# A change to a kernel

A Trainium2 kernel in Tile. Each change is traced through the code before it is run; then its result is given, and at the end why.

## The inputs

From the reference program:

~~~python
D_MODEL = 1024
BATCH = 1
SEQ = 512
DEPTH = 2
CHUNK = 64
N_A_LAYERS = DEPTH // 2
N_B_LAYERS = DEPTH - N_A_LAYERS
A_HEADS = 8
A_HEAD_K = 128
A_HEAD_V = 128
A_QK_WIDTH = A_HEADS * A_HEAD_K
A_V_WIDTH = A_HEADS * A_HEAD_V
A_CONV = 4
A_CONV_WIDTH = 2 * A_QK_WIDTH + A_V_WIDTH
A_IN_WIDTH = 2 * A_QK_WIDTH + 2 * A_V_WIDTH + 2 * A_HEADS
B_HEADS = 16
B_HEAD_DIM = 64
B_WIDTH = B_HEADS * B_HEAD_DIM
LEFT_CHUNKS = 8
BAND = (LEFT_CHUNKS + 1) * CHUNK
REL_CLIP = 256
FFN_DIM = 2816
FFN_CONV = 3
EPS = 1e-6
NEG_INF = -1e30
DEPTH_2 = 1
N_HEADS_SB = 8
HEAD_DIM_SB = 64
D_SB = N_HEADS_SB * HEAD_DIM_SB
N_GROUPS_SGU = 8
GROUP_DIM_SGU = 64
D_SGU = N_GROUPS_SGU * GROUP_DIM_SGU
SGU_CHUNK = 128
Q_BLOCK = 128
IN_WIDTHS = (D_SB, D_SB, D_SB, D_SB, D_SGU, D_SGU, D_SGU, D_MODEL, D_MODEL)
D_IN = 4 * D_SB + 3 * D_SGU + 2 * D_MODEL
_drawn_inputs = setup_inputs
def setup_inputs(seed=0):
    out = dict(first_inputs(seed))
    for name, value in second_inputs(seed + 1).items():
        if name != "x":
            out[name + "_2"] = value
    return out
def setup_inputs(seed=0):
    import zlib
    import numpy as np
    out = dict(_drawn_inputs(seed))
    spreads = {}
    factors = {'a_out_norm': 4.032,
     'kv_norm': 8.0,
     'b_norm': 8.0,
     'b_rel_bias': 5.647,
     'f_norm': 2.693,
     'f_conv_b': 5.509,
     'sgu_ln_g_2': 3.434,
     'sgu_ln_b_2': 3.077,
     'b_spatial_2': 2.938}
    for name, (base, spread) in spreads.items():
        noise = np.random.default_rng([zlib.crc32(name.encode()), seed]).standard_normal(out[name].shape)
        drawn = base * np.exp(spread * noise) if base else spread * noise
        out[name] = __import__('jax').numpy.asarray(drawn.astype(out[name].dtype))
    for name, factor in factors.items():
        out[name] = (out[name] * factor).astype(out[name].dtype)
    return out
~~~

## The kernel

This version passes the check below. Parts that the changes do not touch are left out, as marked.

~~~python
from contextlib import ExitStack
import numpy as np
import concourse.bass as bass
import concourse.tile as tile
from concourse import mybir
F32 = mybir.dt.float32
F32R = mybir.dt.float32r
I32 = mybir.dt.int32
AF = mybir.ActivationFunctionType
ALU = mybir.AluOpType
AX = mybir.AxisListType
P = 128
T = 512
D = 1024
KT = D // P
NC4 = T // P
EPS = 1e-6
NEG = -1e30
A_H = 8
B_H = 16
FF = 2816
FT = FF // P
_VECS = [
    ("a_norm", 8), ("kv_norm", 8), ("b_norm", 8), ("f_norm0", 8), ("f_norm1", 8), ("final_norm", 8),
    ("norm_g_2", 8), ("final_norm_g_2", 8), ("a_out_norm", 1), ("a_A_log", 1), ("a_dt_bias", 1),
    ("a_conv", 24 * 4), ("f_conv0", 44 * 3), ("f_conv1", 44 * 3), ("f_conv_b0", 44), ("f_conv_b1", 44),
]
VOFF = {}
_o = 0
for _n, _w in _VECS:
# ... lines 31 to 46 stand in the diff
        self.tc, self.nc, self.ins, self.out = tc, tc.nc, ins, out
    def weight_blocks(self, names):
        self.worder = list(names)
        self.wnext = 0
        self.wready = {}
    def want(self, key, ahead=2):
        i = self.windex[key]
        while self.wnext < len(self.worder) and self.wnext <= i + ahead:
            self.load_block(self.worder[self.wnext])
            self.wnext += 1
        return self.wready.pop(key)
    def load_block(self, key):
        nc = self.nc
        name, m, k0, nk = key
        src = self.ins[name][m][:, k0 * P:(k0 + nk) * P]
        raw = self.wraw.tile([P, KT * P], F32, tag="raw", name="raw")
        nc.sync.dma_start(out=raw[:, :nk * P], in_=src)
        hi = self.wsp.tile([P, KT * P], F32R, tag="whi", name="whi")
        lo = self.wsp.tile([P, KT * P], F32R, tag="wlo", name="wlo")
        nc.scalar.activation(hi[:, :nk * P], raw[:, :nk * P], AF.Copy)
        nc.vector.tensor_tensor(out=lo[:, :nk * P], in0=raw[:, :nk * P], in1=hi[:, :nk * P].bitcast(F32),
                                op=ALU.subtract)
        self.wready[key] = (hi, lo)
    def gemm(self, name, m, xs):
        nc = self.nc
        ps = self.psg.tile([P, T], F32, tag="g", name="psg")
        nk = len(xs)
        done = 0
        while done < nk:
            n = min(KT, nk - done)
            hi, lo = self.want((name, m, done, n))
            for k in range(n):
                xh, xl = xs[done + k]
                first, last = done + k == 0, done + k == nk - 1
                wh, wl = hi[:, k * P:(k + 1) * P], lo[:, k * P:(k + 1) * P]
                nc.tensor.matmul(ps, wh, xh, start=first, stop=False)
                nc.tensor.matmul(ps, wh, xl, start=False, stop=False)
                nc.tensor.matmul(ps, wl, xh, start=False, stop=last)
            done += n
        return ps
# ... lines 87 to 89 left out
    def rsqrt(self, y, a, t):
        nc = self.nc
        nc.vector.tensor_scalar(out=y.bitcast(I32), in0=a.bitcast(I32), scalar1=-0.5, scalar2=float(0x5f3759df),
                                op0=ALU.mult, op1=ALU.add)
        for _ in range(3):
            nc.vector.tensor_tensor(out=t, in0=y, in1=y, op=ALU.mult)
            nc.vector.scalar_tensor_tensor(out=t, in0=t, scalar=-0.5, in1=a, op0=ALU.mult, op1=ALU.mult)
            nc.vector.scalar_tensor_tensor(out=y, in0=t, scalar=1.5, in1=y, op0=ALU.add, op1=ALU.mult)
    def split(self, src, pool, tag="x", scale=None, bufs=None):
# ... lines 99 to 101 left out
        if scale is None:
            nc.scalar.activation(hi, src, AF.Copy)
            nc.vector.tensor_tensor(out=lo, in0=src, in1=hi.bitcast(F32), op=ALU.subtract)
        else:
            nc.scalar.activation(hi, src, AF.Copy, scale=scale)
            nc.vector.scalar_tensor_tensor(out=lo, in0=src, scalar=scale, in1=hi.bitcast(F32), op0=ALU.mult,
                                           op1=ALU.subtract)
        return hi, lo
    def token_sums(self, sq):
        nc = self.nc
        ps = self.pst.tile([P, T], F32, tag="t", name="pstat")
        for c in range(NC4):
            nc.tensor.matmul(ps[:, c:c + 1], sq[:, c * P:(c + 1) * P], self.ones[:, 0:1], start=True, stop=True)
        return ps[:, 0:NC4]
    def spread(self, col, dst=None):
        nc = self.nc
        ps = self.pst.tile([P, T], F32, tag="t", name="pspread")
        for c in range(NC4):
            dg = self.small.tile([P, P], F32, tag="diag", name="diag")
            nc.vector.tensor_scalar(out=dg, in0=self.ident, scalar1=col[:, c:c + 1], scalar2=None, op0=ALU.mult)
            nc.tensor.matmul(ps[:, c * P:(c + 1) * P], self.ones, dg, start=True, stop=True)
        if dst is None:
            dst = self.rpool.tile([P, T], F32, tag="rb", name="rb")
        nc.scalar.activation(dst, ps, AF.Copy)
        return dst
    def sumsq(self, hs, scales=None):
        nc = self.nc
        acc = None
        for k, h in enumerate(hs):
            sq = self.tmp.tile([P, T], F32, tag="sq", name="sq")
            if scales is None:
                nc.scalar.activation(sq, h, AF.Square)
            else:
                nc.scalar.activation(sq, h, AF.Square, scale=scales[:, k:k + 1])
            if acc is None:
                acc = sq
            else:
                nc.vector.tensor_tensor(out=sq, in0=sq, in1=acc, op=ALU.add)
                acc = sq
        return acc
    def inv_rms(self, acc):
        nc = self.nc
        ps = self.token_sums(acc)
        a = self.small.tile([P, NC4], F32, tag="st", name="st_a")
        y = self.small.tile([P, NC4], F32, tag="st", name="st_y")
        t = self.small.tile([P, NC4], F32, tag="st", name="st_t")
        nc.vector.tensor_scalar(out=a, in0=ps, scalar1=1.0 / D, scalar2=EPS, op0=ALU.mult, op1=ALU.add)
        self.rsqrt(y, a, t)
        return y
    def norm_split(self, hs, g, pool=None):
        return [self.split(h, pool or self.xp, scale=g[:, k:k + 1]) for k, h in enumerate(hs)]
    def setup(self, ctx):
        tc, nc = self.tc, self.nc
        en = ctx.enter_context
        self.const = en(tc.tile_pool(name="const", bufs=1))
        self.hp = en(tc.tile_pool(name="hp", bufs=KT))
        self.wraw = en(tc.tile_pool(name="wraw", bufs=3))
        self.wsp = en(tc.tile_pool(name="wsp", bufs=3))
        self.xp = en(tc.tile_pool(name="xp", bufs=2 * KT))
        self.rpool = en(tc.tile_pool(name="rpool", bufs=2))
        self.small = en(tc.tile_pool(name="small", bufs=6))
        self.tmp = en(tc.tile_pool(name="tmp", bufs=2))
        self.dram = en(tc.tile_pool(name="dram", bufs=1, space=bass.MemoryType.DRAM))
        self.psg = en(tc.tile_pool(name="psg", bufs=3, space=bass.MemoryType.PSUM))
        self.pst = en(tc.tile_pool(name="pst", bufs=5, space=bass.MemoryType.PSUM))
        self.h = [self.load_x(k) for k in range(KT)]
        self.vecs = self.const.tile([P, NVEC], F32, tag="vecs", name="vecs")
        nc.scalar.dma_start(out=self.vecs, in_=self.ins["vecs"])
        cst = self.const.tile([P, 2 * P], F32, tag="cst", name="cst")
        nc.scalar.dma_start(out=cst, in_=self.ins["cst"][:, 0:2 * P])
        self.ident, self.ones = cst[:, 0:P], cst[:, P:2 * P]
    def load_x(self, k):
        t = self.hp.tile([P, T], F32, tag="h", name="h")
        self.nc.sync.dma_start(out=t, in_=self.ins["xT"][k])
        return t
    def chunks(self, t):
        return t.rearrange("p (c i) -> p c i", c=NC4)
    def bc4(self, m):
        return m.unsqueeze(1).to_broadcast([P, NC4, P])
    def conv(self, x, w, taps, out, bias=None):
        nc = self.nc
        wl = w[:, taps - 1:taps]
        if bias is None:
            nc.scalar.activation(out, x, AF.Copy, scale=wl)
        else:
            nc.scalar.activation(out, x, AF.Identity, scale=wl, bias=bias)
        for s in range(1, taps):
            nc.vector.scalar_tensor_tensor(out=out[:, s:], in0=x[:, :T - s], scalar=w[:, taps - 1 - s:taps - s],
                                           in1=out[:, s:], op0=ALU.mult, op1=ALU.add)
    def silu_half(self, out, y, tag="th"):
        nc = self.nc
        th = self.tmp.tile([P, T], F32, tag="th", name="th")
        nc.scalar.activation(th, y, AF.Tanh)
        nc.vector.scalar_tensor_tensor(out=out, in0=th, scalar=1.0, in1=y, op0=ALU.add, op1=ALU.mult)
    def layer_a(self):
# ... lines 197 to 211 stand in the diff
            rb = self.spread(r)
# ... lines 213 to 232 stand in the diff
            nc.vector.tensor_scalar(out=a1, in0=a0, scalar1=1.0, scalar2=None, op0=ALU.add)
            nc.scalar.activation(a3, a1, AF.Ln)
            nc.vector.tensor_scalar(out=a1, in0=a1, scalar1=1.0, scalar2=None, op0=ALU.subtract)
            nc.vector.tensor_scalar(out=a2, in0=a1, scalar1=0.0, scalar2=None, op0=ALU.is_equal)
            nc.vector.tensor_tensor(out=a1, in0=a1, in1=a2, op=ALU.add)
            nc.vector.reciprocal(a1, a1)
            nc.vector.tensor_tensor(out=a3, in0=a3, in1=a1, op=ALU.mult)
            nc.vector.tensor_tensor(out=a3, in0=a3, in1=a2, op=ALU.add)
            nc.vector.tensor_tensor(out=a3, in0=a3, in1=a0, op=ALU.mult)
            nc.vector.scalar_tensor_tensor(out=a3, in0=x, scalar=0.0, in1=a3, op0=ALU.max, op1=ALU.add)
# ... lines 243 to 325 stand in the diff
                nc.vector.tensor_tensor(out=tm, in0=tb[:, 0:m + 1, m:m + 1].to_broadcast([P, m + 1, n]),
                                        in1=ub[:, m:m + 1, m + 1:32].to_broadcast([P, m + 1, n]), op=ALU.mult)
                nc.vector.tensor_tensor(out=tb[:, 0:m + 1, m + 1:32], in0=tb[:, 0:m + 1, m + 1:32], in1=tm,
# ... lines 329 to 463 stand in the diff
            for m in range(KT):
                ps = self.gemm("w_a_out", m, ys)
                self.residual(m, ps)
    def residual(self, m, ps):
        nc = self.nc
        nc.vector.tensor_tensor(out=self.h[m], in0=self.h[m], in1=ps, op=ALU.add)
    def ffn(self, layer):
        tc, nc = self.tc, self.nc
        h = self.h
        with ExitStack() as ctx:
            en = ctx.enter_context
            act = en(tc.tile_pool(name=f"f_act{layer}", bufs=2 * FT))
            ft = en(tc.tile_pool(name=f"f_tmp{layer}", bufs=2))
            cc = en(tc.tile_pool(name=f"f_c{layer}", bufs=1))
            xs = self.norm_split(h, self.vec(f"f_norm{layer}", 0, 8))
            rb = self.spread(self.inv_rms(self.sumsq(h)))
            cw, cb = self.vec(f"f_conv{layer}", 0, 132), self.vec(f"f_conv_b{layer}", 0, 44)
            gw = cc.tile([P, 66], F32, tag="gw", name="gw")
            gb = cc.tile([P, 22], F32, tag="gb", name="gbias")
            nc.vector.tensor_scalar(out=gw, in0=cw[:, :66], scalar1=0.5, scalar2=None, op0=ALU.mult)
            nc.vector.tensor_scalar(out=gb, in0=cb[:, :22], scalar1=0.5, scalar2=None, op0=ALU.mult)
            acts = []
            for f in range(FT):
                ys = []
                for half, w, b, o in ((0, gw, gb, 0), (1, cw, cb, 22)):
                    ps = self.gemm(f"w_up{layer}", f + 22 * half, xs)
                    xr = ft.tile([P, T], F32, tag="xr", name="fxr")
                    nc.vector.tensor_tensor(out=xr, in0=ps, in1=rb, op=ALU.mult)
                    y = ft.tile([P, T], F32, tag=f"y{half}", name="fy")
                    self.conv(xr, w[:, (f + o) * 3:(f + o) * 3 + 3], 3, y, bias=b[:, f + o:f + o + 1])
                    ys.append(y)
                gy, vy = ys
                self.silu_half(gy, gy)
                nc.vector.tensor_tensor(out=gy, in0=gy, in1=vy, op=ALU.mult)
                acts.append(self.split(gy, act, tag="act"))
            for m in range(KT):
                ps = self.gemm(f"w_down{layer}", m, acts)
# ... lines 501 to 506 left out
    def layer_b(self):
        tc, nc = self.tc, self.nc
        h = self.h
        with ExitStack() as ctx:
            en = ctx.enter_context
            px = en(tc.tile_pool(name="b_x", bufs=2 * KT))
            pp = en(tc.tile_pool(name="b_p", bufs=2))
# ... lines 514 to 517 left out
            for pr in range(B_H // 2):
                kT = pp.tile([P, T], F32, tag="k", name="bk")
                ps = self.gemm("w_kv", pr, xk)
                nc.vector.tensor_tensor(out=kT, in0=ps, in1=rb, op=ALU.mult)
                qT = pp.tile([P, T], F32, tag="q", name="bq")
                ps = self.gemm("w_q", pr, xq)
                nc.vector.scalar_tensor_tensor(out=qT, in0=ps, scalar=0.125, in1=rb, op0=ALU.mult, op1=ALU.mult)
                vT = pp.tile([P, T], F32, tag="v", name="bv")
                ps = self.gemm("w_kv", 8 + pr, xk)
# ... lines 527 to 529 left out
                for hh in range(2):
                    hs = slice(64 * hh, 64 * hh + 64)
                    head = 2 * pr + hh
                    rel = self.ins["rel"]
# ... lines 534 to 537 left out
                    for qt in range(NC4):
                        n = (qt + 1) * P
                        pss = self.pst.tile([P, T], F32, tag="t", name="pss")
                        nc.tensor.matmul(pss[:, :n], qT[hs, qt * P:qt * P + P], kT[hs, :n], start=True, stop=True)
                        pe = pp.tile([P, T], F32, tag="pe", name="pe", bufs=4)
                        mx = self.small.tile([P, 1], F32, tag="mx", name="mx")
                        nc.vector.tensor_tensor_reduce(out=pe[:, :n], in0=pss[:, :n], in1=strip[:, :n][:, ::-1],
                                                       scale=-1.0, scalar=3.0e38, op0=ALU.add, op1=ALU.min,
                                                       accum_out=mx)
# ... lines 547 to 564 left out
        ps = self.pst.tile([P, T], F32, tag="t", name="ptok")
# ... lines 566 to 582 left out
    def block2(self):
        tc, nc = self.tc, self.nc
        h = self.h
        with ExitStack() as ctx:
            en = ctx.enter_context
            pp = en(tc.tile_pool(name="c_p", bufs=2))
            cc = en(tc.tile_pool(name="c_c", bufs=1))
# ... lines 590 to 592 left out
            xs = self.norm_split(h, g12)
            r1 = self.inv_rms(self.sumsq(h))
            s2 = self.token_sums(self.sumsq(h, g1))
            a = self.small.tile([P, NC4], F32, tag="st", name="r2a")
            r2 = self.small.tile([P, NC4], F32, tag="st", name="r2")
            t = self.small.tile([P, NC4], F32, tag="st", name="r2t")
# ... lines 599 to 623 left out
            nc.gpsimd.affine_select(out=mdiag, in_=mdiag, pattern=[[-1, P]], base=0, channel_multiplier=1,
                                    compare_op=ALU.is_gt, fill=NEG)
            def project(i, tag, scale=None, bufs=2):
                ps = self.gemm("w_in2", i, xs)
                t = pp.tile([P, T], F32, tag=tag, name=tag, bufs=bufs)
                if scale is None:
                    nc.vector.tensor_tensor(out=t, in0=ps, in1=rb, op=ALU.mult)
                else:
                    nc.vector.scalar_tensor_tensor(out=t, in0=ps, scalar=scale, in1=rb, op0=ALU.mult, op1=ALU.mult)
                return t
            ya = []
            for pr in range(4):
# ... lines 636 to 640 left out
                for hh in range(2):
                    hs = slice(64 * hh, 64 * hh + 64)
                    pt4 = pp.tile([P, NC4, T], F32, tag="pt4", name="pt4c", bufs=2)
                    for qt in range(NC4):
# ... lines 645 to 655 left out
                        nc.vector.tensor_tensor_scan(out=cp[:, :n][:, ::-1], data0=keep[:, :n][:, ::-1],
                                                     data1=zero.to_broadcast([P, n]), initial=1.0, op0=ALU.mult,
# ... lines 658 to 667 left out
            def gelu2(i):
                x = project(i, "sg", bufs=17)
                x2 = self.tmp.tile([P, T], F32, tag="sq", name="x2")
# ... lines 671 to 674 left out
                nc.vector.scalar_tensor_tensor(out=x, in0=x2, scalar=1.0, in1=x, op0=ALU.add, op1=ALU.mult)
                return x
            vs = [gelu2(20 + i) for i in range(4)]
            pmix = [None] * 4
            mixed = [pp.tile([P, T], F32, tag="mx", name="mixed", bufs=4) for _ in range(4)]
            for c in range(NC4):
                pv = self.pst.tile([P, T], F32, tag="t", name="pvt")
                for i in range(4):
                    nc.tensor.transpose(pv[:, i * P:(i + 1) * P], vs[i][:, c * P:(c + 1) * P], self.ident)
                vt = pp.tile([P, T], F32, tag="vt", name="cvt", bufs=1)
                nc.scalar.activation(vt, pv, AF.Copy)
                v3 = vt.rearrange("p (g c) -> p g c", g=8)
                mu = self.small.tile([P, 8], F32, tag="ln", name="mu")
                nc.vector.tensor_reduce(out=mu, in_=v3, op=ALU.add, axis=AX.X)
                nc.vector.tensor_scalar(out=mu, in0=mu, scalar1=1.0 / 64, scalar2=None, op0=ALU.mult)
                nc.vector.tensor_tensor(out=v3, in0=v3, in1=mu.unsqueeze(2).to_broadcast([P, 8, 64]),
                                        op=ALU.subtract)
                sq = self.tmp.tile([P, T], F32, tag="sq", name="lnsq")
                nc.scalar.activation(sq, vt, AF.Square)
                va = self.small.tile([P, 8], F32, tag="ln", name="va")
                nc.vector.tensor_reduce(out=va, in_=sq.rearrange("p (g c) -> p g c", g=8), op=ALU.add, axis=AX.X)
                nc.vector.tensor_scalar(out=va, in0=va, scalar1=1.0 / 64, scalar2=4 * EPS, op0=ALU.mult, op1=ALU.add)
                rs = self.small.tile([P, 8], F32, tag="ln", name="rs")
                rt = self.small.tile([P, 8], F32, tag="ln", name="rst")
                self.rsqrt(rs, va, rt)
                nc.vector.tensor_tensor(out=v3, in0=v3, in1=rs.unsqueeze(2).to_broadcast([P, 8, 64]), op=ALU.mult)
                nc.vector.tensor_tensor(out=vt, in0=vt, in1=lng, op=ALU.mult)
                nc.vector.tensor_tensor(out=vt, in0=vt, in1=lnb, op=ALU.add)
                pm = self.pst.tile([P, T], F32, tag="t", name="pm")
                for i in range(4):
                    for gg in range(2):
                        gi = 2 * i + gg
                        nc.tensor.matmul(pm[64 * gg:64 * gg + 64, i * P:(i + 1) * P], vt[:, gi * 64:gi * 64 + 64],
                                         wsp[:, gi, :], start=True, stop=True)
                for i in range(4):
                    nc.vector.tensor_tensor(out=mixed[i][:, c * P:(c + 1) * P], in0=pm[:, i * P:(i + 1) * P],
                                            in1=bsp[:, i, :], op=ALU.add)
# ... lines 712 to 716 left out
            for lst, base in ((ya, 12), (mixed, 24)):
                for i in range(4):
                    z = project(base + i, "sg", 0.5, bufs=17)
# ... lines 720 to 722 left out
            for i in range(16):
                s = project(28 + i, "sg", bufs=17)
                nc.scalar.activation(s, s, AF.Sigmoid)
                sg.append(s)
# ... lines 727 to 729 left out
            for m in range(KT):
                pa = self.gemm("w_up_a", m, xa)
                nc.vector.tensor_tensor(out=sg[m], in0=sg[m], in1=pa, op=ALU.mult)
                pb = self.gemm("w_up_b", m, xb)
                nc.vector.tensor_tensor(out=sg[8 + m], in0=sg[8 + m], in1=pb, op=ALU.mult)
                nc.vector.tensor_tensor(out=sg[m], in0=sg[m], in1=sg[8 + m], op=ALU.add)
                mg.append(self.split(sg[m], pp, tag="sg", bufs=17))
            for m in range(KT):
                ps = self.gemm("w_out2", m, mg)
                self.residual(m, ps)
    def finish(self):
        nc = self.nc
        rb = self.spread(self.inv_rms(self.sumsq(self.h)))
        g = self.vec("final_norm_g_2", 0, 8)
        for k in range(KT):
            o = self.tmp.tile([P, T], F32, tag="sq", name="fin")
            nc.vector.scalar_tensor_tensor(out=o, in0=self.h[k], scalar=g[:, k:k + 1], in1=rb, op0=ALU.mult,
                                           op1=ALU.mult)
            nc.sync.dma_start(out=self.out[k], in_=o)
    def run(self, phases="A0B1C"):
        order = []
        up = lambda l: [(f"w_up{l}", f + 22 * s, 0, 8) for f in range(FT) for s in range(2)] + [
            (f"w_down{l}", m, k, n) for m in range(KT) for k, n in ((0, 8), (8, 8), (16, 6))]
        for ph in phases:
# ... lines 754 to 761 stand in the diff
            elif ph == "B":
                for pr in range(8):
                    order += [("w_kv", pr, 0, 8), ("w_q", pr, 0, 8), ("w_kv", 8 + pr, 0, 8)]
                order += [("w_b_out", m, 0, 8) for m in range(8)]
            elif ph == "C":
                for pr in range(4):
                    order += [("w_in2", 4 + pr, 0, 8), ("w_in2", pr, 0, 8), ("w_in2", 8 + pr, 0, 8)]
                order += [("w_in2", i, 0, 8) for i in list(range(20, 24)) + list(range(16, 20)) + list(range(12, 16))
                          + list(range(24, 28)) + list(range(28, 44))]
                for m in range(8):
                    order += [("w_up_a", m, 0, 4), ("w_up_b", m, 0, 4)]
                order += [("w_out2", m, 0, 8) for m in range(8)]
        self.weight_blocks(order)
        self.windex = {k: i for i, k in enumerate(order)}
        with ExitStack() as ctx:
            self.setup(ctx)
            for ph in phases:
# ... lines 779 to 782 left out
                elif ph == "C":
                    self.block2()
                    self.finish()
                else:
                    self.ffn(int(ph))
            if phases[-1] != "C":
                for k in range(KT):
                    self.nc.sync.dma_start(out=self.out[k], in_=self.h[k])
def _tiles(w):
    k, m = w.shape
    return np.ascontiguousarray(w.reshape(k // P, P, m // P, P).transpose(2, 1, 0, 3)).reshape(m // P, P, k)
def _cols(v, taps=None):
    if taps is None:
        return v.reshape(-1, P).T
    return v.reshape(taps, -1, P).transpose(2, 1, 0).reshape(P, -1)
def layout(i):
    g = {k: np.asarray(v) for k, v in i.items()}
    d = {}
    d["xT"] = np.ascontiguousarray(g["x"][0].T).reshape(KT, P, T)
    vecs = np.zeros((P, NVEC), np.float32)
# ... lines 803 to 822 left out
    d["cst"] = host_consts()
    wa = g["a_w_in"][0]
    d["w_a_in"] = _tiles(wa[:, :4096])
    ba = np.zeros((D, P), np.float32)
    ba[:, 0:8] = wa[:, 4096:4104]
    ba[:, 32:40] = wa[:, 4104:4112]
    d["w_ba"] = _tiles(ba)
# ... lines 830 to 833 left out
    idx = np.clip(np.arange(640) - 127, -256, 256) + 256
    d["rel"] = np.ascontiguousarray(g["b_rel_bias"][0][:, idx])
# ... lines 836 to 838 left out
    d["w_sp"] = np.ascontiguousarray(g["w_spatial_2"][0].transpose(2, 0, 1))
# ... lines 840 to 860 left out
~~~

## The check

Each version is built for the chip and then run in the instruction-level simulator with its race detector on. The run must end, and the outputs must be finite and agree with the reference within bounds. A version can fail by a data race, a semaphore race, a deadlock, NaN or inf, wrong values, a read of memory that it has not written, or a refusal by the build. The simulator fills memory that was never written with NaN and refuses most reads of bytes that still belong to an earlier tile. Tile gives a tile its slot at its first write; tiles of one tag take their slots in the order in which the code first writes them, while other ready work may be reordered; a deadlock over slots is found when the kernel is built. The race detector takes semaphore waits and drains, with what follows from them, as order. Queue order serves between TensorE's matmuls and transposes, except in the row-tile case below; on another engine it does not order a compute instruction's write after an earlier compute instruction's read, whatever the distance. It also counts as data races, when nothing orders them, two engines on one PSUM bank and 32-partition quadrant, reads included; two matmuls from different row tiles of one tiling mode into one bank and quadrant; and two Pool instructions in which different Q7 cores both read or both write the same 16 partitions, the cores being counted from each operand's start partition. A wait on an engine's compute instruction covers its earlier compute instructions. Most reads of SBUF or PSUM bytes last written under another tensor's name are refused, padding included.

## Change 1, to the kernel above

~~~diff
--- before.py
+++ after.py
@@ -31,16 +31,12 @@
     VOFF[_n] = (_o, _w)
     _o += _w
 NVEC = _o
-CW = 5 * P + T
+CW = 2 * P + T
 def host_consts():
     c = np.zeros((P, CW), np.float32)
     c[:, 0:P] = np.eye(P)
     c[:, P:2 * P] = 1.0
-    j, i = np.arange(P)[:, None], np.arange(P)[None, :]
-    c[:, 2 * P:3 * P] = (j <= i)
-    c[:, 3 * P:4 * P] = (j // 64 == i // 64) & (j // 32 < i // 32)
-    c[:, 4 * P:5 * P] = (j // 64 < i // 64)
-    c[:, 5 * P:] = (np.arange(T) % P != 0)[None, :]
+    c[:, 2 * P:] = (np.arange(T) % P != 0)[None, :]
     return c
 class Kernel:
     def __init__(self, tc, ins, out):
@@ -197,15 +193,17 @@
         tc, nc = self.tc, self.nc
         h = self.h
         vec = self.vec
+        cs_ = [slice(c * P, (c + 1) * P) for c in range(NC4)]
         with ExitStack() as ctx:
             en = ctx.enter_context
             pq = en(tc.tile_pool(name="a_p", bufs=1))
             ptmp = en(tc.tile_pool(name="a_tmp", bufs=2))
             col = en(tc.tile_pool(name="a_col", bufs=1))
-            cst = col.tile([P, CW - 2 * P], F32, tag="acst", name="acst")
-            nc.scalar.dma_start(out=cst, in_=self.ins["cst"][:, 2 * P:])
-            self.causal, self.m32, self.m64 = cst[:, 0:P], cst[:, P:2 * P], cst[:, 2 * P:3 * P]
-            self.chunkm = cst[:, 3 * P:]
+            def big(tag, bufs, pool=pq):
+                t = pool.tile([P, T], F32, tag=tag, name=tag, bufs=bufs)
+                return t
+            chunkm = col.tile([P, T], F32, tag="chunkm", name="chunkm")
+            nc.scalar.dma_start(out=chunkm, in_=self.ins["cst"][:, 2 * P:])
             g = vec("a_norm", 0, 8)
             xs = self.norm_split(h, g)
             r = self.inv_rms(self.sumsq(h))
@@ -213,20 +211,16 @@
             cw = col.tile([P, 24 * 4], F32, tag="cw", name="cw")
             nc.vector.tensor_scalar(out=cw, in0=vec("a_conv", 0, 96), scalar1=0.5, scalar2=None, op0=ALU.mult)
             ps = self.gemm("w_ba", 0, xs)
-            ba = ptmp.tile([P, T], F32, tag="kg", bufs=2, name="ba")
+            ba, cmp_ = big("dt", 3, ptmp), big("dt", 3, ptmp)
+            u0, u1, u2, u3 = big("rr", 2, ptmp), big("rr", 2, ptmp), big("rt", 2, ptmp), big("rt", 2, ptmp)
             nc.vector.tensor_tensor(out=ba[:40], in0=ps[:40], in1=rb[:40], op=ALU.mult)
-            cmp_ = ptmp.tile([P, T], F32, tag="ke", bufs=2, name="cmp")
             nc.gpsimd.memset(cmp_, 0.0)
-            u0 = ptmp.tile([P, T], F32, tag="rr", bufs=2, name="u0")
             nc.scalar.activation(u0[:8], ba[:8], AF.Exp, scale=-1.0)
             nc.vector.tensor_scalar(out=u0[:8], in0=u0[:8], scalar1=1.0, scalar2=None, op0=ALU.add)
             nc.vector.reciprocal(cmp_[:8], u0[:8])
             s_ = slice(32, 40)
             x = ba[s_]
             nc.vector.tensor_scalar(out=x, in0=x, scalar1=vec("a_dt_bias")[s_], scalar2=None, op0=ALU.add)
-            u1 = ptmp.tile([P, T], F32, tag="rt", bufs=1, name="u1")
-            u2 = ptmp.tile([P, T], F32, tag="ux", bufs=1, name="u2")
-            u3 = ptmp.tile([P, T], F32, tag="qt", bufs=1, name="u3")
             a0, a1, a2, a3 = u0[s_], u1[s_], u2[s_], u3[s_]
             nc.vector.scalar_tensor_tensor(out=a0, in0=x, scalar=-1.0, in1=x, op0=ALU.mult, op1=ALU.min)
             nc.scalar.activation(a0, a0, AF.Exp)
@@ -243,83 +237,87 @@
             na = col.tile([P, 1], F32, tag="na", name="na")
             nc.scalar.activation(na[s_], vec("a_A_log")[s_], AF.Exp)
             nc.vector.tensor_scalar(out=a3, in0=a3, scalar1=na[s_], scalar2=-1.0, op0=ALU.mult, op1=ALU.mult)
-            nc.vector.tensor_tensor_scan(out=cmp_[s_], data0=self.chunkm[s_], data1=a3, initial=0.0, op0=ALU.mult,
+            nc.vector.tensor_tensor_scan(out=cmp_[s_], data0=chunkm[s_], data1=a3, initial=0.0, op0=ALU.mult,
                                          op1=ALU.add)
             gd = self.dram.tile([A_H, T], F32, tag="gd", name="gd")
             nc.scalar.dma_start(out=gd, in_=cmp_[s_])
             pc = self.pst.tile([P, T], F32, tag="t", name="pc")
-            for c in range(NC4):
-                nc.tensor.transpose(pc[:, c * P:(c + 1) * P], cmp_[:, c * P:(c + 1) * P], self.ident)
-            beta = col.tile([P, A_H, NC4], F32, tag="beta", name="beta")
-            gcol = col.tile([P, A_H, NC4], F32, tag="gcol", name="gcol")
+            for cs in cs_:
+                nc.tensor.transpose(pc[:, cs], cmp_[:, cs], self.ident)
+            def ctile(name):
+                t = col.tile([P, A_H, NC4], F32, tag=name, name=name)
+                return t
+            beta, gcol, ngcol, glast, ssq, rk, nk, brk, kend, egl, tt = [ctile(n) for n in (
+                "beta", "gcol", "ngcol", "glast", "ssq", "rk", "nk", "brk", "kend", "egl", "ctmp")]
             pcv = pc.rearrange("p (c h) -> p h c", c=NC4)
             nc.vector.tensor_copy(beta, pcv[:, 0:8, :])
             nc.vector.tensor_copy(gcol, pcv[:, 32:40, :])
-            glast = col.tile([P, A_H, NC4], F32, tag="glast", name="glast")
-            ssq = col.tile([P, A_H, NC4], F32, tag="ssq", name="ssq")
-            def decay(hd):
-                gb = ptmp.tile([P, T], F32, tag="gb", name="gb", bufs=2)
+            nc.vector.tensor_scalar(out=ngcol, in0=gcol, scalar1=-1.0, scalar2=None, op0=ALU.mult)
+            def decay(hd, on_act):
+                gb = big("gb", 2, ptmp)
                 nc.scalar.dma_start(out=gb, in_=gd[hd:hd + 1, :].to_broadcast([P, T]))
-                dt = ptmp.tile([P, T], F32, tag="dt", name="dt")
-                for c in range(NC4):
-                    cs = slice(c * P, (c + 1) * P)
-                    nc.vector.tensor_scalar(out=dt[:, cs], in0=gb[:, cs], scalar1=gcol[:, hd, c:c + 1], scalar2=0.0,
-                                            op0=ALU.subtract, op1=ALU.min)
-                nc.scalar.activation(dt, dt, AF.Exp)
+                dt = big("dt", 3, ptmp)
+                for c, cs in enumerate(cs_):
+                    if on_act:
+                        nc.scalar.activation(dt[:, cs], gb[:, cs], AF.Relu, scale=-1.0, bias=gcol[:, hd, c:c + 1])
+                    else:
+                        nc.vector.tensor_scalar(out=dt[:, cs], in0=gb[:, cs], scalar1=ngcol[:, hd, c:c + 1],
+                                                scalar2=0.0, op0=ALU.add, op1=ALU.min)
+                nc.scalar.activation(dt, dt, AF.Exp, scale=-1.0 if on_act else 1.0)
                 return gb, dt
             def project(i, tag, bufs, pool=pq):
                 ps = self.gemm("w_a_in", i, xs)
-                xr = ptmp.tile([P, T], F32, tag="xr", name="xr")
+                xr = big("xr", 2, ptmp)
                 nc.vector.tensor_tensor(out=xr, in0=ps, in1=rb, op=ALU.mult)
-                y = pool.tile([P, T], F32, tag=tag, name=tag, bufs=bufs)
+                y = big(tag, bufs, pool)
                 self.conv(xr, cw[:, i * 4:(i + 1) * 4], 4, y)
                 self.silu_half(y, y)
                 return y
             ks, us = [], []
             for hd in range(A_H):
-                k = project(8 + hd, "k", 8)
+                k = project(8 + hd, "k", 10)
                 ks.append(k)
-                gb, dt = decay(hd)
+                gb, dt = decay(hd, True)
                 pg = self.pst.tile([P, T], F32, tag="t", name="pg")
-                for c in range(NC4):
-                    cs = slice(c * P, (c + 1) * P)
+                for cs in cs_:
                     nc.tensor.matmul(pg[:, cs], k[:, cs], k[:, cs], start=True, stop=True)
-                u = pq.tile([P, T], F32, tag="u", name="u", bufs=9)
+                u = big("u", 9)
                 nc.vector.tensor_tensor(out=u, in0=dt, in1=pg, op=ALU.mult)
                 us.append(u)
-                nc.vector.tensor_copy(glast[:, hd, :], gb[:, P - 1::P])
+                nc.gpsimd.tensor_scalar(out=glast[:, hd, :], in0=gb[:, P - 1::P], scalar1=1.0, scalar2=0.0,
+                                        op0=ALU.mult, op1=ALU.add)
                 dg = self.tmp.tile([P, T], F32, tag="sq", name="dg")
-                nc.vector.tensor_tensor(out=self.chunks(dg), in0=self.chunks(u), in1=self.bc4(self.ident), op=ALU.mult)
+                nc.gpsimd.affine_select(out=self.chunks(dg), in_=self.chunks(u), pattern=[[0, NC4], [1, P]], base=0,
+                                        channel_multiplier=-1, compare_op=ALU.is_equal, fill=0.0)
                 nc.vector.tensor_reduce(out=ssq[:, hd, :], in_=self.chunks(dg), op=ALU.add, axis=AX.X)
-            def ctile(name):
-                t = col.tile([P, A_H, NC4], F32, tag=name, name=name)
-                return t
             nc.vector.tensor_scalar(out=ssq, in0=ssq, scalar1=EPS, scalar2=None, op0=ALU.add)
-            rk, nk, brk, keg, kend, egl, tt = [ctile(n) for n in ("rk", "nk", "brk", "keg", "kend", "egl", "ctmp")]
             self.rsqrt(rk, ssq, tt)
-            nc.vector.tensor_tensor(out=nk, in0=ssq, in1=rk, op=ALU.mult)
             nc.vector.tensor_tensor(out=tt, in0=rk, in1=rk, op=ALU.mult)
             nc.vector.tensor_tensor(out=brk, in0=tt, in1=beta, op=ALU.mult)
+            nc.vector.tensor_tensor(out=nk, in0=ssq, in1=rk, op=ALU.mult)
             nc.vector.tensor_tensor(out=tt, in0=glast, in1=gcol, op=ALU.subtract)
             nc.scalar.activation(kend, tt, AF.Exp)
             nc.scalar.activation(egl, glast, AF.Exp)
-            nc.scalar.activation(keg, gcol, AF.Exp)
             s1 = self.dram.tile([A_H, NC4, 4, 32, 32], F32, tag="s1", name="s1")
             for hd in range(A_H):
                 u = us[hd]
-                for c in range(NC4):
-                    cs = slice(c * P, (c + 1) * P)
-                    nc.vector.tensor_scalar(out=u[:, cs], in0=u[:, cs], scalar1=brk[:, hd, c:c + 1], scalar2=None,
-                                            op0=ALU.mult)
+                for c, cs in enumerate(cs_):
+                    if hd % 2:
+                        nc.scalar.activation(u[:, cs], u[:, cs], AF.Copy, scale=brk[:, hd, c:c + 1])
+                    else:
+                        nc.vector.tensor_scalar(out=u[:, cs], in0=u[:, cs], scalar1=brk[:, hd, c:c + 1], scalar2=None,
+                                                op0=ALU.mult)
                 for b in range(4):
                     nc.scalar.dma_start(out=s1[hd, :, b].rearrange("c j i -> j c i"),
                                         in_=self.chunks(u)[32 * b:32 * b + 32, :, 32 * b:32 * b + 32])
-            ub = pq.tile([P, 32, 32], F32, tag="ub", name="ub", bufs=1)
+            ubt = pq.tile([P, 2, T], F32, tag="kv", name="ubt", bufs=3)
+            tbt = pq.tile([P, 2, T], F32, tag="kv", name="tbt", bufs=3)
+            ub = ubt.rearrange("p a (b i) -> p (a b) i", i=32)
+            tb = tbt.rearrange("p a (b i) -> p (a b) i", i=32)
             nc.scalar.dma_start(out=ub, in_=s1.rearrange("h c b j i -> (h c b) j i"))
-            tb = pq.tile([P, 32, 32], F32, tag="tb", name="tb", bufs=1)
             tx = pq.tile([P, 256], F32, tag="tx", name="tx", bufs=1)
-            nc.gpsimd.memset(tb, 0.0)
-            nc.gpsimd.memset(tb.rearrange("p a b -> p (a b)")[:, 0::33], 1.0)
+            nc.gpsimd.memset(tbt, 0.0)
+            nc.gpsimd.memset(tbt.rearrange("p a b -> p (a b)")[:, 0::33], 1.0)
             for m in range(31):
                 n = 31 - m
                 tm = tx[:, 0:(m + 1) * n].rearrange("p (a b) -> p a b", b=n)
@@ -329,135 +327,143 @@
                                         op=ALU.subtract)
             s2 = self.dram.tile([A_H, NC4, 4, 32, 32], F32, tag="s2", name="s2")
             nc.scalar.dma_start(out=s2.rearrange("h c b j i -> (h c b) j i"), in_=tb)
+            x32, x64 = big("x32", 1), big("x64", 1)
+            nc.gpsimd.memset(x32, 0.0)
+            nc.gpsimd.memset(x64, 0.0)
             def inverse(hd):
-                u = us[hd]
-                rr = ptmp.tile([P, T], F32, tag="rr", bufs=2, name="rr")
+                u = self.chunks(us[hd])
+                v32, v64 = self.chunks(x32), self.chunks(x64)
+                rr = big("rr", 2, ptmp)
                 nc.gpsimd.memset(rr, 0.0)
                 for b in range(4):
                     nc.scalar.dma_start(out=self.chunks(rr)[32 * b:32 * b + 32, :, 32 * b:32 * b + 32],
                                         in_=s2[hd, :, b].rearrange("c j i -> j c i"))
-                rt = ptmp.tile([P, T], F32, tag="rt", bufs=1, name="rt")
+                for b in (0, 64):
+                    nc.vector.tensor_copy(v32[b:b + 32, :, b + 32:b + 64], u[b:b + 32, :, b + 32:b + 64])
+                nc.scalar.activation(v64[0:64, :, 64:P], u[0:64, :, 64:P], AF.Copy)
+                rt = big("rt", 2, ptmp)
                 nc.vector.transpose(rt, rr)
-                for lev, mask in enumerate((self.m32, self.m64)):
-                    x = ptmp.tile([P, T], F32, tag="ux", bufs=1, name="ux")
-                    nc.vector.tensor_tensor(out=self.chunks(x), in0=self.chunks(u), in1=self.bc4(mask), op=ALU.mult)
+                for lev, xx in enumerate((x32, x64)):
                     pq1 = self.pst.tile([P, T], F32, tag="t", name="pq1")
-                    for c in range(NC4):
-                        cs = slice(c * P, (c + 1) * P)
-                        nc.tensor.matmul(pq1[:, cs], x[:, cs], rt[:, cs], start=True, stop=True)
-                    qt = ptmp.tile([P, T], F32, tag="qt", bufs=1, name="qt")
+                    for cs in cs_:
+                        nc.tensor.matmul(pq1[:, cs], xx[:, cs], rt[:, cs], start=True, stop=True)
+                    qt = big("qt", 1, ptmp)
                     nc.scalar.activation(qt, pq1, AF.Copy)
                     pr = self.pst.tile([P, T], F32, tag="t", name="pr")
-                    for c in range(NC4):
-                        cs = slice(c * P, (c + 1) * P)
+                    for cs in cs_:
                         nc.tensor.matmul(pr[:, cs], qt[:, cs], rr[:, cs], start=True, stop=True)
                     if lev == 0:
                         pt = self.pst.tile([P, T], F32, tag="t", name="pt")
-                        for c in range(NC4):
-                            cs = slice(c * P, (c + 1) * P)
+                        for cs in cs_:
                             nc.tensor.matmul(pt[:, cs], rr[:, cs], qt[:, cs], start=True, stop=True)
                         nc.vector.tensor_tensor(out=rt, in0=rt, in1=pt, op=ALU.subtract)
                         nc.vector.tensor_tensor(out=rr, in0=rr, in1=pr, op=ALU.subtract)
                     else:
-                        ti = pq.tile([P, T], F32, tag="u", name="ti", bufs=9)
+                        ti = big("u", 9)
                         nc.vector.tensor_tensor(out=ti, in0=rr, in1=pr, op=ALU.subtract)
                 return ti
-            qs, vs = [], []
-            for hd in range(A_H):
-                qs.append(project(hd, "q", 8))
-                vs.append(project(16 + hd, "h", KT, self.hp))
-            zw = []
-            ys = []
-            for hd in range(A_H):
-                ti = inverse(hd)
+            qs, vs = {}, {}
+            def qv(hd):
+                qs[hd] = project(hd, "q", 6)
+                vs[hd] = project(16 + hd, "h", KT, self.hp)
+            def prep(hd):
                 k, q, v = ks[hd], qs[hd], vs[hd]
-                gb, dt = decay(hd)
+                gb, at = decay(hd, False)
                 pa = self.pst.tile([P, T], F32, tag="t", name="pa")
-                for c in range(NC4):
-                    cs = slice(c * P, (c + 1) * P)
+                for cs in cs_:
                     nc.tensor.matmul(pa[:, cs], k[:, cs], q[:, cs], start=True, stop=True)
-                at = ptmp.tile([P, T], F32, tag="at", bufs=1, name="at")
-                nc.vector.tensor_tensor(out=self.chunks(dt), in0=self.chunks(dt), in1=self.bc4(self.causal),
-                                        op=ALU.mult)
-                nc.vector.tensor_tensor(out=at, in0=dt, in1=pa, op=ALU.mult)
-                pqt = self.pst.tile([P, T], F32, tag="t", name="pqt")
-                for c in range(NC4):
-                    cs = slice(c * P, (c + 1) * P)
-                    nc.tensor.transpose(pqt[:, cs], q[:, cs], self.ident)
-                sqq = self.small.tile([P, NC4], F32, tag="st", name="sqq")
-                junk = self.tmp.tile([P, T], F32, tag="sq", name="junk")
-                for c in range(NC4):
-                    cs = slice(c * P, (c + 1) * P)
-                    nc.scalar.activation(junk[:, cs], pqt[:, cs], AF.Square, accum_out=sqq[:, c:c + 1])
+                nc.vector.tensor_tensor(out=at, in0=at, in1=pa, op=ALU.mult)
+                nc.gpsimd.affine_select(out=self.chunks(at), in_=self.chunks(at), pattern=[[0, NC4], [1, P]], base=0,
+                                        channel_multiplier=-1, compare_op=ALU.is_ge, fill=0.0)
                 pk = self.pst.tile([P, T], F32, tag="t", name="pk")
+                for cs in cs_:
+                    nc.tensor.transpose(pk[:, cs], k[:, cs], self.ident)
                 pv = self.pst.tile([P, T], F32, tag="t", name="pv")
-                for c in range(NC4):
-                    cs = slice(c * P, (c + 1) * P)
-                    nc.tensor.transpose(pk[:, cs], k[:, cs], self.ident)
+                for cs in cs_:
                     nc.tensor.transpose(pv[:, cs], v[:, cs], self.ident)
-                kg = ptmp.tile([P, T], F32, tag="kg", bufs=2, name="kg")
-                ke = ptmp.tile([P, T], F32, tag="ke", bufs=2, name="ke")
-                vt = ptmp.tile([P, T], F32, tag="vt", bufs=1, name="vt")
-                for c in range(NC4):
-                    cs = slice(c * P, (c + 1) * P)
-                    nc.scalar.activation(kg[:, cs], pk[:, cs], AF.Copy, scale=keg[:, hd, c:c + 1])
+                kv = pq.tile([P, 2, T], F32, tag="kv", name="kv", bufs=3)
+                ke, vt = kv[:, 0], kv[:, 1]
+                for c, cs in enumerate(cs_):
                     nc.vector.tensor_scalar(out=ke[:, cs], in0=pk[:, cs], scalar1=kend[:, hd, c:c + 1], scalar2=None,
                                             op0=ALU.mult)
                     nc.scalar.activation(vt[:, cs], pv[:, cs], AF.Copy, scale=nk[:, hd, c:c + 1])
+                pqt = self.pst.tile([P, T], F32, tag="t", name="pqt")
+                for cs in cs_:
+                    nc.tensor.transpose(pqt[:, cs], q[:, cs], self.ident)
+                sqq = self.small.tile([P, NC4], F32, tag="sqq", name="sqq", bufs=3)
+                for c, cs in enumerate(cs_):
+                    nc.scalar.activation(pqt[:, cs], pqt[:, cs], AF.Square, accum_out=sqq[:, c:c + 1])
                 nc.scalar.activation(gb, gb, AF.Exp)
                 nc.vector.tensor_tensor(out=q, in0=q, in1=gb, op=ALU.mult)
-                state = None
-                ob = ptmp.tile([P, T], F32, tag="ob", bufs=1, name="ob")
-                ms = self.small.tile([P, NC4], F32, tag="st", name="ms")
-                for c in range(NC4):
-                    cs = slice(c * P, (c + 1) * P)
-                    pd = self.pst.tile([P, 4, P], F32, tag="t", name="pd")
-                    if state is not None:
-                        nc.tensor.matmul(pd[:, 0], kg[:, cs], ti[:, cs], start=True, stop=True)
-                        wt = ptmp.tile([P, P], F32, tag="wt", name="wt")
-                        nc.vector.tensor_scalar(out=wt, in0=pd[:, 0], scalar1=-1.0, scalar2=None, op0=ALU.mult)
-                    nc.tensor.matmul(pd[:, 1], ti[:, cs], vt[:, cs], start=True, stop=state is None)
-                    if state is not None:
-                        nc.tensor.matmul(pd[:, 1], wt, state, start=False, stop=True)
-                    vr = ptmp.tile([P, P], F32, tag="vr", name="vr")
-                    nc.vector.tensor_scalar(out=vr, in0=pd[:, 1], scalar1=brk[:, hd, c:c + 1], scalar2=None,
-                                            op0=ALU.mult)
-                    if state is not None:
-                        nc.tensor.matmul(pd[:, 2], q[:, cs], state, start=True, stop=False)
-                    nc.tensor.matmul(pd[:, 2], at[:, cs], vr, start=state is None, stop=True)
-                    if c < NC4 - 1:
-                        nc.tensor.matmul(pd[:, 3], ke[:, cs], vr, start=True, stop=True)
-                        ns = ptmp.tile([P, P], F32, tag="state", name="ns", bufs=4)
-                        if state is None:
-                            nc.vector.tensor_copy(ns, pd[:, 3])
-                        else:
-                            nc.vector.scalar_tensor_tensor(out=ns, in0=state, scalar=egl[:, hd, c:c + 1],
-                                                           in1=pd[:, 3], op0=ALU.mult, op1=ALU.add)
-                        state = ns
-                    junk2 = self.small.tile([P, P], F32, tag="diag", name="junk2")
-                    nc.scalar.activation(junk2, pd[:, 2], AF.Square, accum_out=ms[:, c:c + 1])
-                    nc.vector.tensor_copy(ob[:, cs], pd[:, 2])
+                nc.vector.tensor_tensor(out=k, in0=k, in1=gb, op=ALU.mult)
+                ob = big("ob", 2, ptmp)
+                ms = self.small.tile([P, NC4], F32, tag="ms", name="ms", bufs=3)
+                return dict(hd=hd, k=k, q=q, at=at, ke=ke, vt=vt, sqq=sqq, ob=ob, ms=ms, state=None)
+            def chain(w, c):
+                hd, cs, state = w["hd"], cs_[c], w["state"]
+                pd = self.pst.tile([P, 4, P], F32, tag="t", name="pd")
+                vin = w["vt"][:, cs]
+                if state is not None:
+                    nc.tensor.matmul(pd[:, 0], w["k"][:, cs], state, start=True, stop=True)
+                    vi = ptmp.tile([P, P], F32, tag="vi", name="vi", bufs=2)
+                    nc.vector.tensor_tensor(out=vi, in0=vin, in1=pd[:, 0], op=ALU.subtract)
+                    vin = vi
+                nc.tensor.matmul(pd[:, 1], w["ti"][:, cs], vin, start=True, stop=True)
+                vr = ptmp.tile([P, P], F32, tag="vr", name="vr", bufs=3)
+                nc.vector.tensor_scalar(out=vr, in0=pd[:, 1], scalar1=brk[:, hd, c:c + 1], scalar2=None, op0=ALU.mult)
+                if c < NC4 - 1:
+                    nc.tensor.matmul(pd[:, 3], w["ke"][:, cs], vr, start=True, stop=True)
+                    ns = ptmp.tile([P, P], F32, tag="state", name="ns", bufs=4)
+                    if state is None:
+                        nc.vector.tensor_copy(ns, pd[:, 3])
+                    else:
+                        nc.vector.scalar_tensor_tensor(out=ns, in0=state, scalar=egl[:, hd, c:c + 1], in1=pd[:, 3],
+                                                       op0=ALU.mult, op1=ALU.add)
+                    w["state"] = ns
+                if state is not None:
+                    nc.tensor.matmul(pd[:, 2], w["q"][:, cs], state, start=True, stop=False)
+                nc.tensor.matmul(pd[:, 2], w["at"][:, cs], vr, start=state is None, stop=True)
+                nc.scalar.activation(w["ob"][:, cs], pd[:, 2], AF.Copy)
+                nc.scalar.activation(pd[:, 2], pd[:, 2], AF.Square, accum_out=w["ms"][:, c:c + 1])
+            def finish(w):
+                ob = w["ob"]
                 fa = self.small.tile([P, NC4], F32, tag="st", name="fa")
                 fy = self.small.tile([P, NC4], F32, tag="st", name="fy")
                 ft = self.small.tile([P, NC4], F32, tag="st", name="ft")
-                nc.vector.tensor_scalar(out=fa, in0=sqq, scalar1=EPS, scalar2=EPS * P, op0=ALU.add, op1=ALU.mult)
-                nc.vector.scalar_tensor_tensor(out=fa, in0=ms, scalar=1.0 / P, in1=fa, op0=ALU.mult, op1=ALU.add)
+                nc.vector.tensor_scalar(out=fa, in0=w["sqq"], scalar1=EPS, scalar2=EPS * P, op0=ALU.add, op1=ALU.mult)
+                nc.vector.scalar_tensor_tensor(out=fa, in0=w["ms"], scalar=1.0 / P, in1=fa, op0=ALU.mult, op1=ALU.add)
                 self.rsqrt(fy, fa, ft)
-                for c in range(NC4):
-                    cs = slice(c * P, (c + 1) * P)
+                for c, cs in enumerate(cs_):
                     nc.vector.tensor_scalar(out=ob[:, cs], in0=ob[:, cs], scalar1=fy[:, c:c + 1], scalar2=None,
                                             op0=ALU.mult)
                 po = self.pst.tile([P, T], F32, tag="t", name="po")
-                for c in range(NC4):
-                    cs = slice(c * P, (c + 1) * P)
+                for cs in cs_:
                     nc.tensor.transpose(po[:, cs], ob[:, cs], self.ident)
-                ps = self.gemm("w_a_in", 24 + hd, xs)
-                z = pq.tile([P, T], F32, tag="k", name="z", bufs=8)
+                ps = self.gemm("w_a_in", 24 + w["hd"], xs)
+                z = big("k", 10)
                 nc.vector.scalar_tensor_tensor(out=z, in0=ps, scalar=0.5, in1=rb, op0=ALU.mult, op1=ALU.mult)
                 self.silu_half(z, z)
                 nc.vector.scalar_tensor_tensor(out=z, in0=z, scalar=vec("a_out_norm"), in1=po, op0=ALU.mult,
                                                op1=ALU.mult)
-                ys.append(z)
+                return z
+            for hd in range(4):
+                qv(hd)
+            ys = []
+            for p0 in range(0, A_H, 2):
+                ws = []
+                for hd in (p0, p0 + 1):
+                    ti = inverse(hd)
+                    w = prep(hd)
+                    w["ti"] = ti
+                    ws.append(w)
+                for c in range(NC4):
+                    for w in ws:
+                        chain(w, c)
+                for hd in (p0 + 4, p0 + 5):
+                    if hd < A_H:
+                        qv(hd)
+                for w in ws:
+                    ys.append(finish(w))
             ys = [self.split(y, self.xp) for y in ys]
             for m in range(KT):
                 self.h[m] = self.load_x(m)
@@ -754,8 +760,11 @@
             if ph == "A":
                 order.append(("w_ba", 0, 0, 8))
                 order += [("w_a_in", 8 + i, 0, 8) for i in range(8)]
-                order += [("w_a_in", i + o, 0, 8) for i in range(8) for o in (0, 16)]
-                order += [("w_a_in", 24 + i, 0, 8) for i in range(8)]
+                order += [("w_a_in", i + o, 0, 8) for i in range(4) for o in (0, 16)]
+                for p0 in range(0, 8, 2):
+                    if p0 < 4:
+                        order += [("w_a_in", i + o, 0, 8) for i in (p0 + 4, p0 + 5) for o in (0, 16)]
+                    order += [("w_a_in", 24 + i, 0, 8) for i in (p0, p0 + 1)]
                 order += [("w_a_out", m, 0, 8) for m in range(8)]
             elif ph in "01":
                 order += up(int(ph))
~~~

### Trace

1. Hunks in order.
- Host: `CW` falls from 5P+T to 2P+T; the chunk mask moves to columns 2P onward.
- Layer A head: `big`, `cs_`, and `chunkm` [128,512] in `col`.
- Scratch: `ba`, `cmp_` on tag dt (3); `u0..u3` on rr and rt (2 each).
- Columns: `ctile` moves up, `ngcol` is new, `keg` goes.
- `decay` gains a ScalarE form. `k` has 10 slots; `glast` and `dg` move to GpSimd.
- `ub`, `tb` become views of two kv tiles.
- `inverse` uses `x32`, `x64` in place of masks.
- The head loop becomes `prep`, `chain`, `finish` over pairs; q has 6 slots; sqq and ms get their own tags.
- `run` reorders the weights.

2. Is the constant sliced consistently? `c[:, 2 * P:]` is 512 wide and is read by `self.ins["cst"][:, 2 * P:]` into a 512-wide tile. The ident and ones slice 0:256 is unchanged. The removed attributes pointed into the closed `col` pool, and no later phase reads them.

3. Scratch first writes: `ba[:40]`, then memset of all of `cmp_`, both on dt. `u0[:8]` is written and read on rows 0..7; `a0` is written by the min line before Exp. `a1`, then `a3` by Ln, then `a2` by is_equal, are each written before being read. Two live tiles per tag fit rr (2) and rt (2). The full-height transpose reads only `cmp_`, which memset covers.

4. Is the ScalarE decay equal to the old one? Relu(-gb+gcol) = max(gcol-gb,0); Exp with scale -1 gives exp(min(gb-gcol,0)). In the other form `ngcol` is added and min 0 taken, the same value. Both exponents are at most zero, so no overflow. `ngcol` is written from `gcol` before any call.

5. `dg`: the pattern `[[0, NC4], [1, P]]` with multiplier -1 gives i-p; is_equal keeps the diagonal and fills 0 elsewhere. The keep-on-true sense agrees with `mdiag`, where p-i>0 is kept and the rest becomes NEG. `glast` is gb*1+0 at columns 127, 255, 383, 511. All operands are SBUF, as GpSimd needs, and every Pool operand here starts at partition 0.

6. kv views: a has stride 512 and b stride 32 with 16 blocks, so (a b) is 32 blocks of 32, contiguous. The diagonal view 0::33 over 1024 has 32 entries, 0 to 1023. The largest `tm` is at m=15: 16*16=256, equal to `tx`. `ubt` and `tbt` take two of three slots, and their last reads (the m loop, the s2 DMA) precede the `prep` tiles that need those slots.

7. Do `x32` and `x64` reproduce the masks? The old m32 needs the same 64-block with j//32 < i//32: rows 0..31 by columns 32..63 and rows 64..95 by columns 96..127. The copies with b=0 and b=64 write exactly those. m64 is rows 0..63, columns 64..127, the ScalarE copy. Everything else was zeroed once and no later head writes it. For head 1 the copies follow head 0's matmul reads of the same tile; Tile records WAR dependencies and inserts the waits.

8. Inverse lifetimes: `rr` and `rt` have one live each and `qt` one; level 0 holds pq1, pr, pt, three of five banks. Tag u: eight `us` plus `ti0` makes nine. `ti1` needs a slot; `us[0]` had its last read in inverse(0). Pair 3 at most holds a few. No cycle.

9. Algebra of the chain. Old: sum_j ti[j,i] v[j] minus (kg.T ti).T state. New: `pd[:, 0]` is (k*exp(g)).T @ state, [token, dv]; `vi` = vt minus that; `pd[:, 1]` = ti.T @ vi. The two are equal. Does scaling `k` in place spoil a reader? `pa`, and `pk` feeding `ke`, are emitted earlier in `prep`; later inverses read `us`. `pqt` and `pa` likewise read q before its product with gb. The causal select keeps i-p>=0, the old j<=i, and `at` is finite before it.

10. Accumulation bits. A start clears the bank's bits in the quadrants, as the Trainium skill's PSUM page says. Order in `pd`, c=1: region 0 (complete, read), region 1, region 3, then region 2 started with q,state and finished with at,vr. No start in that bank falls between region 2's two matmuls in code order, and Tile gives TensorE pairs on one bank queue order. At c=0 region 2 is one starting matmul; at c=3 region 3 is absent and `state` is still set. The other head's `pd` is another bank.

11. ScalarE in-place Square on `pqt` and `pd[:, 2]`: ScalarE may read and write PSUM in fp32. The Copy into `ob` reads before the Square overwrites; queue order alone would not cover that WAR, but Tile tracks it, same-engine included. DVE reading `pd[:, 3]` beside ScalarE on `pd[:, 2]` is a bank hazard; Tile serialises same-bank pairs of two engines. The accumulator output overwrote an unwritten `ms` column before as well.

12. Slots across pairs. State: old w0, old w1, new w0 make three of 4. vr: one live at a time, of 3; vi one of 2. `at` two of 3; kv two of 3; ob two of 2, freed by `finish` before the next pair's first chain write. sqq and ms two of 3. k: 8 keys + z0, z1 = 10; z2 reuses k0, dead after its chain; pair 3 has six z, k6, k7, then z6, z7: ten. q: 4, then q4, q5 = 6; q6 reuses q0. hp: v0..v7 replace `h`, whose last readers were the split and `sumsq`; `load_x` follows the chains.

13. Weight order. Calls: (0,16),(1,17),(2,18),(3,19); pair 0: 4,20,5,21,24,25; pair 2: 6,22,7,23,26,27; then 28,29 and 30,31. The `run` list gives the same sequence, so `want` always loads at most two blocks ahead.

14. Space, layer A pools in bytes, common columns omitted. Before: pq 18432+16384+16384+4096+4096+1024=60416; ptmp 40960; acst 3584; sum 104960. After: pq 18432+20480+12288+12288+1024+2048+2048=68608; ptmp dt 6144, rr, rt, gb, xr, ob 20480, qt 2048, vi 1024, vr 1536, state 2048=33280; chunkm 2048; sum 103936. It shrinks by 1024. The column tiles number eleven both times. `small` grows by 6 slots of 32 bytes, 192, kept through every phase; the other phases' full totals stand partly in lines left out, and the growth is small.

15. Weighing. No fault was met. The riskiest new access is the in-place scaling of `k` together with the reordered `pd` group; emission of `pk` and `pa` before the product, and region 2's group standing last, close it. What remains is an unforeseen builder rule on the in-place PSUM activations or the GpSimd forms. The forecast is a pass.

Verdict before the run: it passes the check (chance of passing: 85 in 100).

### Result

The version passed the check.

## Why change 1 passed

A near version produced NaN or inf:

~~~text
NonfiniteError: dt.float32@gb_519_set:[[512, 128], [1, 128]]_acted has 93 nonfinite elements, 0.567626953125%
~~~

From that version to this one:

~~~diff
--- before.py
+++ after.py
@@ -254,10 +254,15 @@
             nc.vector.tensor_copy(gcol, pcv[:, 32:40, :])
             nc.vector.tensor_scalar(out=ngcol, in0=gcol, scalar1=-1.0, scalar2=None, op0=ALU.mult)
-            def decay(hd):
+            def decay(hd, on_act):
                 gb = big("gb", 2, ptmp)
                 nc.scalar.dma_start(out=gb, in_=gd[hd:hd + 1, :].to_broadcast([P, T]))
                 dt = big("dt", 3, ptmp)
                 for c, cs in enumerate(cs_):
-                    nc.scalar.activation(dt[:, cs], gb[:, cs], AF.Exp, bias=ngcol[:, hd, c:c + 1])
+                    if on_act:
+                        nc.scalar.activation(dt[:, cs], gb[:, cs], AF.Relu, scale=-1.0, bias=gcol[:, hd, c:c + 1])
+                    else:
+                        nc.vector.tensor_scalar(out=dt[:, cs], in0=gb[:, cs], scalar1=ngcol[:, hd, c:c + 1],
+                                                scalar2=0.0, op0=ALU.add, op1=ALU.min)
+                nc.scalar.activation(dt, dt, AF.Exp, scale=-1.0 if on_act else 1.0)
                 return gb, dt
             def project(i, tag, bufs, pool=pq):
@@ -273,10 +278,10 @@
                 k = project(8 + hd, "k", 10)
                 ks.append(k)
-                gb, dt = decay(hd)
+                gb, dt = decay(hd, True)
                 pg = self.pst.tile([P, T], F32, tag="t", name="pg")
                 for cs in cs_:
                     nc.tensor.matmul(pg[:, cs], k[:, cs], k[:, cs], start=True, stop=True)
                 u = big("u", 9)
-                nc.vector.scalar_tensor_tensor(out=u, in0=dt, scalar=1.0, in1=pg, op0=ALU.min, op1=ALU.mult)
+                nc.vector.tensor_tensor(out=u, in0=dt, in1=pg, op=ALU.mult)
                 us.append(u)
                 nc.gpsimd.tensor_scalar(out=glast[:, hd, :], in0=gb[:, P - 1::P], scalar1=1.0, scalar2=0.0,
@@ -364,9 +369,9 @@
             def prep(hd):
                 k, q, v = ks[hd], qs[hd], vs[hd]
-                gb, at = decay(hd)
+                gb, at = decay(hd, False)
                 pa = self.pst.tile([P, T], F32, tag="t", name="pa")
                 for cs in cs_:
                     nc.tensor.matmul(pa[:, cs], k[:, cs], q[:, cs], start=True, stop=True)
-                nc.vector.scalar_tensor_tensor(out=at, in0=at, scalar=1.0, in1=pa, op0=ALU.min, op1=ALU.mult)
+                nc.vector.tensor_tensor(out=at, in0=at, in1=pa, op=ALU.mult)
                 nc.gpsimd.affine_select(out=self.chunks(at), in_=self.chunks(at), pattern=[[0, NC4], [1, P]], base=0,
                                         channel_multiplier=-1, compare_op=ALU.is_ge, fill=0.0)
~~~

The easiest place to break was `decay`. `gd` holds running log-decay sums that fall along each chunk. For a column token earlier than the row token, `gb` minus `gcol` is positive, and with a steep decay its exponential exceeds fp32.

The near version ran `AF.Exp` with `bias=ngcol[:, hd, c:c + 1]` first and clamped only later, with `scalar=1.0` and `op0=ALU.min`. Its message names a [128, 128] view derived from `gb` with 93 nonfinite elements; 93 of 16384 is the printed 0.567626953125%. The ScalarE result itself was thus already nonfinite, likely inf in that unused triangle.

This version clamps the exponent first. One form takes `AF.Relu` of `gcol` minus `gb`, then `AF.Exp` with scale -1.0. The other adds `ngcol`, takes the min with 0.0, then the exponential. Every exponent is at most 0, so every result is at most about 1. The passing kernel did the same with `op0=ALU.subtract, op1=ALU.min`.

The deciding rule comes from the message: in the simulator an activation's own result must be finite, even where a later min would turn inf into 1. The near version's result on a chip was not run.

The trace in hindsight. Step 4 decided it: both forms of `decay` bound the exponent at zero before `AF.Exp`, which is exactly what the near version lacked. Step 15 ranked the in-place scaling of `k` and the `pd` order as riskiest, though the one failure shown lay in `decay`; that ranking was a judgement.

Recounted: 104960 and 103936 bytes in step 14, ten `k` slots and six `q` slots in step 12, 32 diagonal entries and the 256-element `tm` in step 6. Step 14 left the other phases' totals open because their lines are left out.

The pass settles, for the build and simulator, the in-place PSUM activations, the GpSimd forms and the space.

To carry over. When a clamp and an exponential are merged or moved between engines, check that the exponent is bounded before the exponential in every branch, including entries that a mask later discards.
